# A change to a kernel

A Trainium2 kernel in raw Bass. Each change is traced through the code before it is run; then its result is given, and at the end why.

## The inputs

From the reference program:

~~~python
D_MODEL = 1024
BATCH = 1
SEQ = 512
DEPTH = 2
CHUNK = 64
Q_BLOCK = 128
N_A_LAYERS = DEPTH // 2
N_B_LAYERS = DEPTH - N_A_LAYERS
CONV_WIDTH = 31
D_FF = 4 * D_MODEL
N_HEADS = 8
QK_NOPE_DIM = 128
QK_ROPE_DIM = 64
QK_HEAD_DIM = QK_NOPE_DIM + QK_ROPE_DIM
V_HEAD_DIM = 128
Q_LORA_RANK = 384
KV_LORA_RANK = 256
ROPE_BASE = 10000.0
RMS_EPS = 1e-6
LN_EPS = 1e-5
DEPTH_2 = 1
DN_HEADS = 4
DN_HEAD_DIM = 128
DN_WIDTH = DN_HEADS * DN_HEAD_DIM
DN_QKV_WIDTH = 3 * DN_WIDTH
DN_CONV = 4
DN_CHUNK = 64
SWA_HEADS = 8
SWA_KV_HEADS = 2
SWA_HEAD_DIM = 64
SWA_GROUP = SWA_HEADS // SWA_KV_HEADS
SWA_WIDTH = SWA_HEADS * SWA_HEAD_DIM
SWA_KV_WIDTH = SWA_KV_HEADS * SWA_HEAD_DIM
WINDOW = 128
SWA_BLOCK = 128
REL_BUCKETS = 32
REL_MAX_DIST = 128
N_BRANCHES = 2
D_FF_2 = ((8 * D_MODEL // 3 + 255) // 256) * 256
D_IN = DN_QKV_WIDTH + DN_WIDTH + 2 * DN_HEADS + SWA_WIDTH + 2 * SWA_KV_WIDTH + N_BRANCHES * D_MODEL
EPS = 1e-6
_drawn_inputs = setup_inputs
def setup_inputs(seed=0):
    out = dict(first_inputs(seed))
    for name, value in second_inputs(seed + 1).items():
        if name != "x":
            out[name + "_2"] = value
    return out
def setup_inputs(seed=0):
    import zlib
    import numpy as np
    out = dict(_drawn_inputs(seed))
    spreads = {}
    factors = {'conv_b_pw1': 2.763,
     'conv_ln_b': 2.687,
     'mla_q_norm_g': 3.72,
     'attn_norm_2': 8.0,
     'dn_out_norm_2': 8.0,
     'swa_q_norm_2': 8.0,
     'swa_k_norm_2': 8.0,
     'swa_sinks_2': 200.0,
     'rel_bias_2': 23.291,
     'ffn_norm_2': 7.877}
    for name, (base, spread) in spreads.items():
        noise = np.random.default_rng([zlib.crc32(name.encode()), seed]).standard_normal(out[name].shape)
        drawn = base * np.exp(spread * noise) if base else spread * noise
        out[name] = __import__('jax').numpy.asarray(drawn.astype(out[name].dtype))
    for name, factor in factors.items():
        out[name] = (out[name] * factor).astype(out[name].dtype)
    return out
~~~

## The kernel

This version passes the check below. Parts that the changes do not touch are left out, as marked.

~~~python
import math
from contextlib import ExitStack
import concourse.bass as bass
from concourse import mybir
from concourse.alu_op_type import AluOpType as ALU
F32 = mybir.dt.float32
F32R = mybir.dt.float32r
ACT = mybir.ActivationFunctionType
AX_X = mybir.AxisListType.X
P = 128
SEQ = 512
TT = SEQ // P
D = 1024
DT = D // P
D_FF = 4096
FF_BLOCKS = D_FF // D
# ... lines 17 to 100 left out
def build(nc, A, out):
    ctx = ExitStack()
    with ctx:
# ... lines 104 to 115 left out
        Y = sb("Y", [P, DT, SEQ])
# ... lines 117 to 120 left out
        RS = sb("RS", [P, SEQ])
# ... lines 122 to 124 left out
        ps = ctx.enter_context(nc.psum_tensor("ps", [P, 8, SEQ], F32))
        SUMS, ROOT, SHIFT, REST_MEAN = 4, 5, 0, 3
# ... lines 127 to 155 left out
        dn_square = (E[:, 5, :], RS[:, :])
# ... lines 157 to 224 left out
        shift_summed, shift_ready, tile_shifted, products_shifted, rest_summed, rest_squared, var_ready, centred = map(
            sem, ("shift_summed", "shift_ready", "tile_shifted", "products_shifted", "rest_summed", "rest_squared", "var_ready",
                  "centred"))
        mean_ready, rest_centred = sem("mean_ready"), sem("rest_centred")
# ... lines 229 to 284 left out
        def rs_pair(tok=slice(0, SEQ)):
            return RS[:, tok].unsqueeze(1).to_broadcast([P, 2, tok.stop - tok.start])
# ... lines 287 to 301 left out
        def _(sp):
# ... lines 303 to 324 left out
            for c, n in runs(2, N_CHUNK, (START["pw2"] + 2, START["ffn_1"] + 4)
                              + tuple(range(START["ffn_0"] + 4, START["ffn_0"] + 5 + SW_H)) + tuple(range(START["side"] + 4, START["side"] + 13))):
                if START["side"] + 4 <= c < START["side"] + 12:
                    j = c - START["side"] - 4
                    emptied(sp, START["side"] + j)
                    sp.dma_start(branch_scratch.ap()[j], RS[:, :]).then_inc(branch_stored, 16)
# ... lines 331 to 365 left out
        def _(pool):
            def rest(c, h=0):
# ... lines 368 to 371 left out
                pool.tensor_tensor(wlo[:, p, 0:w], wraw[:, p, 0:w], whi[:, p, 0:w],
                                   ALU.subtract).then_inc(lo_ready, 1)
            def add_products(j, h=0):
                for i in range(1, POOL_TAPS):
# ... lines 376 to 378 left out
                    pool.tensor_tensor(pool_sum[j % 2], product[0] if i == 1 else pool_sum[j % 2], product[i],
                                       ALU.add).then_inc(products_added, 1)
# ... lines 381 to 389 left out
            def shift(j):
                pool.wait_ge(conv_ready, j + 1)
                pool.tensor_tensor(Y[:, j, :], Y[:, j, :], RS[:, :], ALU.subtract).then_inc(tile_shifted, 1)
# ... lines 393 to 399 left out
            pool.tensor_tensor(pool_sum[1], pool_sum[1], RS[:, :], ALU.subtract).then_inc(products_shifted, 1)
# ... lines 401 to 403 left out
            pool.wait_ge(mean_ready, 1)
            for j in range(DT // 2, DT):
                pool.tensor_tensor(Y[:, j, :], Y[:, j, :], RS[:, :], ALU.subtract).then_inc(rest_centred, 1)
            def out_rest():
# ... lines 408 to 411 left out
                pool.tensor_tensor(wlo[:, p, 0:CW // 2], wraw[:, p, 0:CW // 2], whi[:, p, 0:CW // 2],
                                   ALU.subtract).then_inc(out_lo, 1)
                pool.wait_ge(hi_ready, c + 1)
                pool.tensor_tensor(wlo[:, p, CW // 2:CW], wraw[:, p, CW // 2:CW], whi[:, p, CW // 2:CW],
                                   ALU.subtract).then_inc(lo_ready, 1)
# ... lines 417 to 433 left out
        def _(act):
# ... lines 435 to 439 left out
            def head(c, h=0):
# ... lines 441 to 447 left out
                act.activation(whi[:, p, 0:w], wraw[:, p, 0:w], ACT.Copy).then_inc(hi_ready, 1)
# ... lines 449 to 465 left out
            def split_heads(name, dst, n=8, j0=0):
                for j in range(j0, j0 + n):
                    act.wait_ge(root_read, READS0[name] + j + 1)
                    act.activation(dst(j), NT[:, (SPLIT0[name] + j) % 2, :], ACT.Copy).then_inc(split_hi, 1)
            def root_table():
                act.preload_act_table_set("natural_log_exp_and_others")
            def boundary(i):
# ... lines 473 to 481 left out
                def post_root_of(half):
                    act.wait_ge(post_summed, 2 * i + half + 1)
                    step(act.activation(POST[half], POST[half], ACT.Ln, scale=1.0 / D, bias=eps_rms))
                    act.activation(POST[half], POST[half], ACT.Exp, scale=-0.5).then_inc(post_root, 1)
                def high(s, j, half):
                    (name, at, hi, _), hi_sem, _, _ = pre_norms(i)[s]
                    act.wait_ge(resid_half, DT * i + DT // 2 * half + j // 2 + 1)
                    act.activation(hi[:, j, TOK[half]], resid[:, j, TOK[half]], ACT.Copy,
# ... lines 490 to 495 left out
                for m in range(2):
# ... lines 497 to 503 left out
                    if m == 0 and i == MIX0:
                        act.wait_ge(rel_summed, 1)
                        act.activation(rel_rows, ps[0:SW_H, 6, 0:RELW], ACT.Copy).then_inc(rel_copied, 1)
# ... lines 507 to 530 left out
            def pre_root_of(i):
                act.wait_ge(pre_summed, i + 1)
                sums = ps[:, PRE_SUMS[i], :]
                step(act.activation(sums, sums, ACT.Ln, scale=1.0 / D, bias=eps_rms))
                act.activation(RS[:, :], sums, ACT.Exp, scale=-0.5).then_inc(pre_root, 1)
# ... lines 536 to 543 left out
            def first_weights(c, half):
# ... lines 545 to 547 left out
                return act.activation(whi[:, c, w], wraw[:, c, w], ACT.Copy)
            first_weights(0, 0).then_inc(first_hi, 1)
            root("mix0_pre", D, eps_rms)
# ... lines 551 to 554 left out
            first_weights(1, 1).then_inc(hi_ready, 1)
            split_heads("mix0_pre", lambda j: xh[:, j, :], 2, 6)
            act.wait_ge(vecs_loaded, 16)
            act.wait_ge(ones_loaded, 16)
            act.preload_act_table_set("sigmoid_and_others")
            c0 = START["pw1"]
            def tap_weights(j, h=0):
                if not isinstance(h, int) or j + 2 * h >= 2:
                    act.wait_ge(pe_taps_done, h * 2 + (j - 1))
                for k in range(PE_TAPS):
                    ins = act.activation(diag[j % 2][k], ident, ACT.Copy, scale=tap(k, j, h))
                ins.then_inc(diag_ready, 1)
            def sigmoid(j, h=0):
                multiplied(act, c0 + j, h)
                bias_ = (vec("b_pw1", DT + 2 * h + j) if isinstance(h, int) else
                         PV[:, bass.ds(h * 2 + (VEC["b_pw1"] + DT + j), 1)])
                act.activation(SQ[:, j % 2, :], ps[:, 2 * (j % 2) + 1, :], ACT.Sigmoid,
                               bias=bias_).then_inc(gate_ready, 1)
            def conv_products(j, h=0):
                gated(act, j, h)
                for i in range(POOL_TAPS):
                    if i >= 4:
                        act.wait_ge(products_added, h * (2 * POOL_TAPS - 2) +
                                    (j * (POOL_TAPS - 1) + max(1, i - 4)))
                    elif i == 0 and not (isinstance(h, int) and j == 0):
                        act.wait_ge(products_added, h * (2 * POOL_TAPS - 2) + j * (POOL_TAPS - 1))
                    src = shifted(PE_TAPS + i, j, h)
                    act.activation(product[i].unsqueeze(1), src.unsqueeze(1) if isinstance(h, int) else src, ACT.Copy,
                                   scale=tap(PE_TAPS + i, j, h)).then_inc(products_scaled, 1)
            tap_weights(0)
            tap_weights(1)
            for i in range(LAST_TAPS):
                act.activation(last_diag[i], ident, ACT.Copy, scale=tap(PE_TAPS + POOL_TAPS + i, 1, DT // 2 - 1))
            sigmoid(0)
            head(c0 + 2)
            conv_products(0)
            sigmoid(1)
            head(c0 + 3)
            conv_products(1)
            with act.Fori(1, DT // 2 - 1) as h:
                for j in range(2):
                    tap_weights(j, h)
                    sigmoid(j, h)
                    head(c0 + j + 2, h)
                    conv_products(j, h)
            for j in range(2):
                tap_weights(j, DT // 2 - 1)
                if j:
                    act.wait_ge(shift_summed, 1)
                    step(act.activation(ps[:, SHIFT, :], ps[:, SHIFT, :], ACT.Copy, scale=1.0 / P))
                    act.activation(RS[:, :], ps[:, SHIFT, :], ACT.Copy).then_inc(shift_ready, 1)
                sigmoid(j, DT // 2 - 1)
                head(c0 + j + DT)
                conv_products(j, DT // 2 - 1)
            root_table()
            for j in range(DT):
                if j < DT - 1:
                    act.wait_ge(tile_shifted, j + 1)
                else:
                    act.wait_ge(conv_ready, DT)
                square("ln", Y[:, j, :], j)
            act.wait_ge(rest_summed, 1)
            act.activation(NT[:, 0, :], ps[:, REST_MEAN, :], ACT.Square, scale=1.0 / D).then_inc(rest_squared, 1)
            act.activation(RS[:, :], ps[:, REST_MEAN, :], ACT.Copy, scale=1.0 / D).then_inc(mean_ready, 1)
            act.wait_ge(var_ready, 1)
            step(act.activation(ps[:, ROOT, :], ps[:, SUMS, :], ACT.Ln, bias=eps_ln))
            act.activation(ps[:, ROOT, :], ps[:, ROOT, :], ACT.Exp, scale=-0.5).then_inc(root_ready, 1)
            base = SPLIT0["ln"]
            for j in range(DT):
                act.wait_ge(root_read, READS0["ln"] + j + 1)
                if j >= 2:
                    act.wait_ge(split_done, base + j - 1)
                step(act.activation(NT[:, (base + j) % 2, :], Y[:, j, :], ACT.Silu,
                                    scale=vec("ln_g", j), bias=vec("ln_b", j)))
                act.activation(hh[:, j, :], NT[:, (base + j) % 2, :], ACT.Copy).then_inc(split_hi, 1)
            root_table()
            c0 = START["pw2"]
            boundary(MIX0)
            def ffn(layer):
                c0 = START[f"ffn_{layer}"]
                def block_of(b, n=8):
                    for j in range(n):
                        c = c0 + j
                        p = c % 2
                        first = isinstance(b, int) and b == 0
                        if j < 4:
                            emptied(act, c, b * 4)
                            if first and j == 1:
                                head(c + 2)
                            if not isinstance(b, int) or 4 * b + j >= 2:
                                act.wait_ge(hidden_ready, b * 4 + (16 * layer + j - 1))
                            t = Z[:, 2 * p:2 * p + 2, :]
                            act.activation(hh[:, 2 * j:2 * j + 2, :], t, ACT.Square)
                            act.activation(Z[:, 4 + 2 * p:6 + 2 * p, :], t, ACT.Square).then_inc(hidden_sq, 1)
                        if not (first and j < 2):
                            head(c + 2, b * 4)
                head(c0 + 2)
                pre_root_of(2 * layer)
                block_of(0)
                with act.Fori(1, FF_BLOCKS - 1) as b:
                    block_of(b)
                block_of(FF_BLOCKS - 1, 4)
                boundary(2 * layer + 1)
            ffn(0)
            def copy_pair(c, dst):
                multiplied(act, c)
                act.activation(dst, ps[:, pair(c):pair(c) + 2, :], ACT.Copy).then_inc(pair_free[c % 2], 1)
            pre_root_of(FFN0)
            c0 = START["latent"]
            emptied(act, c0)
            for j in range(2):
                square("kv", E[:, j, :], j)
            head(c0 + 3)
            root("kv", KV_LORA, eps_rms)
            split_heads("kv", lambda j: xh[:, j, :], 2)
            emptied(act, c0 + 1)
            square("q", E[:, 3, :], 0)
            head(c0 + 4)
            emptied(act, c0 + 2)
            square("q", E[:, 4, :], 1)
            c = START["uk"]
            copy_pair(c, Z[:, 0:2, :])
            head(c + 2)
            square("q", E[:, 5, :], 2)
            copy_pair(c + 1, Z[:, 2:4, :])
            head(c + 3)
# ... lines 681 to 692 left out
            for m in range(4):
                c = START["uv"] + m
                multiplied(act, c)
                act.activation(V[:, :, m * 256:(m + 1) * 256],
                               ps[:, pair(c):pair(c) + 2, :].rearrange("p b (t n) -> p (b t) n", n=256),
                               ACT.Copy).then_inc(pair_free[c % 2], 1)
# ... lines 699 to 702 left out
            def attend(n_keys, scale, group, dst):
                def back(it):
# ... lines 705 to 708 left out
                    act.activation(SQ[:, it % 2, 0:nk], ps[:, TURN[it % 2], 0:nk], ACT.Copy).then_inc(probs_back, 1)
                def output(g):
                    act.wait_ge(pv_done, group * (g + 1))
                    act.activation(dst(g), ps[:, OUTPUT[g % 2], :], ACT.Copy).then_inc(split_hi, 1)
# ... lines 713 to 749 left out
            act.activation(sv_tok.rearrange("p (b t n) -> p b t n", t=2, n=P), sv_ba[:, :, :, 0:P],
                           ACT.Copy).then_inc(pair_free[c % 2], 1)
# ... lines 752 to 759 left out
            def decays():
                act.wait_ge(decay_summed, 1)
                act.activation(cols("cum"), ps[:, STAT, 0:16], ACT.Copy)
# ... lines 763 to 774 left out
            def unit_back(u):
# ... lines 776 to 778 left out
                act.activation(unit_halves(SQ[:, u % 2, :], u), unit_halves(ps[:, UNIT_TURN, :], u),
                               ACT.Copy).then_inc(probs_back, 1)
            def unit_output(j):
                act.wait_ge(pv_done, UNIT0 + 4 * (j + 1))
                act.activation(hh[:, 4 + j, :], ps[:, UNIT_OUT, :], ACT.Copy).then_inc(split_hi, 1)
            def z_copy(s):
# ... lines 785 to 789 left out
                act.activation(Z[:, s, :], ps[:, slot_bank(s), :], ACT.Copy).then_inc(
# ... lines 791 to 834 left out
            def copy_out(n):
                r = other_rows(n)
                act.wait_ge(o_ready, n + 1)
                act.activation(out_tile(n // 2)[r], by_head(ps[r, WS, :]), ACT.Copy).then_inc(o_copied, 1)
            def norm_out(t):
# ... lines 840 to 847 left out
                for h in range(DN_H):
                    ins = act.activation(out_tile(t)[:, h, :], out_tile(t)[:, h, :], ACT.Copy,
                                         scale=col("ba", DN_H * t + h))
                ins.then_inc(out_scaled, 1)
            def side_sigmoid(j):
                act.wait_ge(side_clamped, j + 1)
                step(act.activation(RS[:, :], RS[:, :], ACT.Exp, scale=-1.0))
                step(act.activation(RS[:, :], RS[:, :], ACT.Ln, bias=1.0))
                act.activation(RS[:, :], RS[:, :], ACT.Exp, scale=-1.0).then_inc(side_gated, 1)
            for t in range(TT):
# ... lines 858 to 867 left out
                for h in range(DN_H):
                    k, hp = DN_H * t + h, slice(h * P, (h + 1) * P)
                    act.activation(kbe[:, hp], ps[:, K_TOK, hp], ACT.Copy, scale=col("beta_exp", k))
                    act.activation(k_rev(t)[:, h, :], ps[:, K_TOK, hp], ACT.Copy, scale=col("rev_exp", k))
                    ins = act.activation(vb_u(t)[:, h, :], ps[:, V_TOK, hp], ACT.Copy, scale=col("beta", k))
# ... lines 873 to 876 left out
                act.activation(a_turn, ps[:, A_TURN, :], ACT.Copy).then_inc(at_ready, 1)
# ... lines 878 to 885 left out
                act.activation(state_w[par], by_head(ps[:, W_BANK, :]), ACT.Copy).then_inc(w_copied, 1)
                act.wait_ge(u_ready, t + 1)
                act.activation(vb_u(t), by_head(ps[:, U_BANK, :]), ACT.Copy).then_inc(u_copied, 1)
# ... lines 889 to 899 left out
            def out_weights():
# ... lines 901 to 903 left out
                act.activation(whi[:, p, 0:CW // 2], wraw[:, p, 0:CW // 2], ACT.Copy).then_inc(out_hi, 1)
                act.activation(whi[:, p, CW // 2:CW], wraw[:, p, CW // 2:CW], ACT.Copy).then_inc(hi_ready, 1)
            merge_gates(0)
            for i in range(DN_H):
                act.wait_ge(gated_ready, i + 1)
                act.activation(hh[:, 4 + i, :], ps[:, OUT_TURN + i, :], ACT.Copy).then_inc(split_hi, 1)
# ... lines 910 to 912 left out
            for m in range(4):
# ... lines 914 to 920 left out
                act.activation(xh[:, 2 * m:2 * m + 2, :], ps[:, pair(c):pair(c) + 2, :], ACT.Copy).then_inc(merged_hi, 1)
# ... lines 922 to 924 left out
            def out_boundary():
# ... lines 926 to 932 left out
                def high(j, half):
                    added(j // 2, half)
                    act.activation(hi[:, j, TOK[half]], resid[:, j, TOK[half]], ACT.Copy,
# ... lines 936 to 959 left out
            for c0, n, k0 in gated_blocks():
                for j in range(n):
# ... lines 962 to 968 left out
                    act.activation(in_form(c, hh[:, j, :]), value, ACT.Copy).then_inc(hidden_hi, 1)
# ... lines 970 to 973 left out
        def _(dve):
# ... lines 975 to 981 left out
            def norm_split(name, src, gain, hi, lo, n=8, between=None, ahead_of_last_low=None):
# ... lines 983 to 986 left out
                def rest(j):
                    dve.wait_ge(split_hi, base + j + 1)
                    dve.tensor_tensor(lo(j), NT[:, (base + j) % 2, :], hi(j), ALU.subtract).then_inc(split_done, 1)
# ... lines 990 to 1001 left out
            def weights_low(c):
# ... lines 1003 to 1006 left out
                dve.tensor_tensor(wlo[:, p, 0:w], wraw[:, p, 0:w], whi[:, p, 0:w], ALU.subtract).then_inc(lo_ready, 1)
            def boundary(i, full, evacuate):
# ... lines 1009 to 1019 left out
                def add(m, half):
                    dve.wait_ge(scaled, 2 * DT * i + DT * half + 2 * m + 2)
                    r = resid[:, 2 * m:2 * m + 2, TOK[half]]
                    dve.tensor_tensor(r, r, Y[:, 2 * m:2 * m + 2, TOK[half]], ALU.add).then_inc(resid_half, 1)
                def low(s, j, half):
                    (name, at, hi, lo), hi_sem, lo_sem, base = pre_norms(i)[s]
                    dve.wait_ge(hi_sem, base + DT * half + j + 1)
                    dve.scalar_tensor_tensor(out=lo[:, j, TOK[half]], in0=resid[:, j, TOK[half]], scalar=vec(name, at + j),
                                             in1=hi[:, j, TOK[half]], op0=ALU.mult,
                                             op1=ALU.subtract).then_inc(lo_sem, 1)
                for m in range(2):
# ... lines 1031 to 1035 left out
                    ins = dve.tensor_tensor(NT[:, m, :], SQ[:, 0, :], SQ[:, 1, :], ALU.add)
                    if m:
                        step(ins)
                        ins = dve.tensor_tensor(presum, NT[:, 0, :], NT[:, 1, :], ALU.add)
# ... lines 1040 to 1043 left out
                for n in range(2):
                    ins = dve.tensor_tensor(presum[:, TOK[0]], presum[:, TOK[0]], sq_half[:, n, :], ALU.add)
# ... lines 1046 to 1055 left out
                add(0, 0)
                add(1, 0)
# ... lines 1058 to 1062 left out
                add(2, 0)
# ... lines 1064 to 1068 left out
                add(3, 0)
# ... lines 1070 to 1076 left out
                for m in range(2):
                    scale(2 * m, 1)
                    scale(2 * m + 1, 1)
                    add(m, 1)
                for m in range(2):
# ... lines 1082 to 1085 left out
                    add(m + 2, 1)
# ... lines 1087 to 1091 left out
                for half in range(2):
                    dve.wait_ge(pre_sq, DT * i + DT // 2 * (half + 1))
                    for n in (4, 2, 1):
                        ins = dve.tensor_tensor(Z[:, 0:n, TOK[half]], Z[:, 0:n, TOK[half]], Z[:, n:2 * n, TOK[half]],
                                                ALU.add)
# ... lines 1097 to 1106 left out
            for m in range(1, DT // 2):
                dve.wait_ge(squares_ready, 2 * m + 2)
                step(dve.tensor_tensor(Y[:, 0:2, :], Y[:, 0:2, :], Y[:, 2 * m:2 * m + 2, :], ALU.add))
            dve.tensor_tensor(Y[:, 0, :], Y[:, 0, :], Y[:, 1, :], ALU.add).then_inc(squares_added, 1)
            dve.wait_ge(vecs_loaded, 16)
            def first_weights_low(c, w, ready, done):
                ready()
                dve.tensor_tensor(wlo[:, c, w], wraw[:, c, w], whi[:, c, w], ALU.subtract).then_inc(done, 1)
# ... lines 1115 to 1122 left out
            def gate(j, h=0):
# ... lines 1124 to 1129 left out
                dve.scalar_tensor_tensor(out=dst, in0=ps[:, 2 * at:2 * at + 1, :], scalar=bias_,
                                         in1=SQ[:, at:at + 1, :], op0=ALU.add, op1=ALU.mult).then_inc(pair_free[at], 1)
            def tap_add(j, h, chain, m, done, taps=DVE_TAPS, shifted_sum=False):
# ... lines 1133 to 1136 left out
                x = shifted(k, j, h)
                if isinstance(h, int):
                    x = x.unsqueeze(1)
                was = acc
                if m:
                    dve.wait_ge(taps_done, done)
                elif chain == 0:
                    dve.wait_ge(pe_taps_done, h * 2 + (j + 1))
                elif shifted_sum:
                    dve.wait_ge(products_shifted, 1)
                    was = pool_sum[at].unsqueeze(1)
                else:
                    dve.wait_ge(products_added, h * (2 * POOL_TAPS - 2) + (j + 1) * (POOL_TAPS - 1))
                    was = pool_sum[at].unsqueeze(1)
                last = chain and m == taps - even - 1
                dve.scalar_tensor_tensor(out=NT[:, at:at + 1, :] if last else acc, in0=x, scalar=tap(k, j, h), in1=was,
                                         op0=ALU.mult, op1=ALU.add).then_inc(taps_done, 1)
            def tile_sum(j, h, done):
                at = j % 2
                dve.wait_ge(taps_done, done)
                t = 2 * h + j if isinstance(h, int) else h * 2 + j
                summed = Y[:, t:t + 1, :] if isinstance(h, int) else Y[:, bass.ds(t, 1), :]
                b_dw = vec("b_dw", t) if isinstance(h, int) else PV[:, bass.ds(h * 2 + (VEC["b_dw"] + j), 1)]
                dve.scalar_tensor_tensor(out=summed, in0=ps[:, TAP_BANK[at]:TAP_BANK[at] + 1, :],
                                         in1=NT[:, at:at + 1, :], op0=ALU.add, op1=ALU.add,
                                         scalar=b_dw).then_inc(conv_ready, 1)
            def end_and_begin(j, h, n):
                for m in range(HALF_CHAIN):
                    tap_add(j - 1, h, 1, HALF_CHAIN + m, n + (2 * m - 1))
                    tap_add(j, h, 0, m, n + 2 * m)
                tile_sum(j - 1, h, n + (2 * HALF_CHAIN - 1))
            def middle(j, h, n, first, last):
                for m in range(first, last):
                    tap_add(j, h, 1, m, n + (2 * m - 1))
                    tap_add(j, h, 0, HALF_CHAIN + m, n + 2 * m)
            gate(0)
            evens = 2 * HALF_CHAIN - 1
            for m in range(evens):
                tap_add(0, 0, 0, m, m)
            gate(1)
            for m in range(HALF_CHAIN):
                tap_add(0, 0, 1, m, evens + m)
            tap_add(0, 0, 0, evens, evens)
            begun = 3 * HALF_CHAIN
            with dve.Fori(0, DT // 2 - 1) as h:
                for j in range(1, 3):
                    n = h * (2 * DVE_TAPS) + (begun + (j - 1) * DVE_TAPS)
                    end_and_begin(j, h, n)
                    middle(j, h, n + 2 * HALF_CHAIN, 0, 1)
                    gate(j + 1, h)
                    middle(j, h, n + 2 * HALF_CHAIN, 1, HALF_CHAIN)
            j, h, left = 1, DT // 2 - 1, DVE_TAPS - LAST_TAPS
            n = begun + (DT - 2) * DVE_TAPS
            for m in range(HALF_CHAIN):
                tap_add(0, h, 1, HALF_CHAIN + m, n + m - (m == 0))
            n += HALF_CHAIN
            tile_sum(0, h, n)
            tap_add(1, h, 0, 0, n, left)
            for m in range(left // 2):
                tap_add(1, h, 0, m + 1, n + max(2 * m, 1), left)
                tap_add(1, h, 1, m, n + 2 * m + 1, left, True)
            tile_sum(1, h, n + left)
# ... lines 1199 to 1210 stand in the diff
                if j < DT:
                    if j < DT // 2:
                        dve.wait_ge(centred, j + 1)
                    else:
                        dve.wait_ge(rest_centred, j - DT // 2 + 1)
                    dve.tensor_tensor(Y[:, j, :], Y[:, j, :], ps[:, ROOT, :], ALU.mult).then_inc(root_read, 1)
                    if j == 0:
                        centre(DT // 2 - 1)
                if j >= 1:
                    dve.wait_ge(split_hi, SPLIT0["ln"] + j)
                    dve.tensor_tensor(hl[:, j - 1, :], NT[:, (SPLIT0["ln"] + j - 1) % 2, :], hh[:, j - 1, :],
                                      ALU.subtract).then_inc(split_done, 1)
            def out_of(m, half, c):
                return Y[:, 2 * m:2 * m + 2, TOK[half]], half_bank(c, half)
            def mix_boundary(i):
                def full(m):
                    c = LAST[i] - 3 + m
                    if i == MIX0:
                        for n in range(2):
                            ins = dve.tensor_scalar(Y[:, 2 * m + n, :], ps[:, pair(c) + n, :], vec("b_pw2", 2 * m + n),
                                                    None, ALU.add)
                        return ins
                    return dve.tensor_copy(Y[:, 2 * m:2 * m + 2, :], ps[:, pair(c):pair(c) + 2, :])
                def half_of(m, half):
                    c = LAST[i] - 3 + m
                    if i == MIX0:
                        for n in range(2):
                            ins = dve.tensor_scalar(Y[:, 2 * m + n, TOK[half]], half_bank(c, half)[:, n, :],
                                                    vec("b_pw2", 2 * m + n), None, ALU.add)
                        return ins
                    y, x = out_of(m, half, c)
                    return dve.tensor_copy(y, x)
                boundary(i, full, half_of)
            def ffn(layer):
                c0 = START[f"ffn_{layer}"]
                def block_of(b, n=8):
                    for j in range(n):
                        c = c0 + j
                        p = c % 2
                        multiplied(dve, c, b * 4)
                        if j < 4:
                            t = Z[:, 2 * p:2 * p + 2, :]
                            if isinstance(b, int) and b == 0 and j < 2:
                                for half in range(2):
                                    ins = dve.scalar_tensor_tensor(out=t[:, :, TOK[half]], in0=half_bank(c, half),
                                                                   scalar=0.0, in1=rs_pair(TOK[half]), op0=ALU.max,
                                                                   op1=ALU.mult)
                            else:
                                ins = dve.scalar_tensor_tensor(out=t, in0=ps[:, 2 * p:2 * p + 2, :], scalar=0.0,
                                                               in1=rs_pair(), op0=ALU.max, op1=ALU.mult)
                            ins.then_inc(pair_free[p], 1)
                            dve.wait_ge(hidden_sq, b * 4 + (16 * layer + j + 1))
                            dve.tensor_tensor(hl[:, 2 * j:2 * j + 2, :], Z[:, 4 + 2 * p:6 + 2 * p, :],
                                              hh[:, 2 * j:2 * j + 2, :], ALU.subtract).then_inc(hidden_ready, 1)
                        else:
                            y = Y[:, 2 * (j - 4):2 * (j - 4) + 2, :]
                            if isinstance(b, int) and b == 0:
                                ins = dve.tensor_copy(y, ps[:, 2 * p:2 * p + 2, :])
                            else:
                                ins = dve.tensor_tensor(y, y, ps[:, 2 * p:2 * p + 2, :], ALU.add)
                            ins.then_inc(pair_free[p], 1)
                def full(m):
                    c = c0 + 28 + m
                    y, x = Y[:, 2 * m:2 * m + 2, :], ps[:, pair(c):pair(c) + 2, :]
                    return dve.tensor_tensor(y, y, x, ALU.add)
                def half_of(m, half):
                    y, x = out_of(m, half, c0 + 28 + m)
                    return dve.tensor_tensor(y, y, x, ALU.add)
                dve.wait_ge(pre_root, 2 * layer + 1)
                block_of(0)
                with dve.Fori(1, FF_BLOCKS - 1) as b:
# ... lines 1282 to 1309 left out
            def rope(r, src, dsts):
# ... lines 1311 to 1313 left out
                for n, (dst, p) in enumerate(dsts):
                    ins = dve.tensor_tensor(dst, NT[p, 0, :], NT[p, 1, :], ALU.add)
# ... lines 1316 to 1322 left out
            def attend(n_keys, group, name):
                def output(g):
                    dve.wait_ge(split_hi, SPLIT0[name] + g + 1)
                    dve.tensor_tensor(hl[:, g, :], ps[:, OUTPUT[g % 2], :], hh[:, g, :],
                                      ALU.subtract).then_inc(split_done, 1)
# ... lines 1328 to 1388 left out
            def unit_begin(u):
# ... lines 1390 to 1392 left out
                step(dve.scalar_tensor_tensor(out=scores, in0=scores, scalar=SW_D ** -0.5,
                                              in1=bias[:, 2 * j:2 * j + 2, 2 * P - unit_keys(u):2 * P],
                                              op0=ALU.mult, op1=ALU.add))
# ... lines 1396 to 1400 left out
            def unit_finish(u):
                dve.wait_ge(probs_ready, UNIT0 + u + 1)
                for h in range(2):
                    ins = dve.tensor_scalar(unit_col("row_sum", u, h), unit_col("row_sum", u, h),
                                            unit_col("sink_exp", u, h), None, ALU.add)
# ... lines 1406 to 1412 left out
            def unit_low(j):
                dve.wait_ge(split_hi, SPLIT0["swa"] + j + 1)
                dve.tensor_tensor(hl[:, 4 + j, :], ps[:, UNIT_OUT, :], hh[:, 4 + j, :],
                                  ALU.subtract).then_inc(split_done, 1)
            def dn_tap(s, back):
# ... lines 1418 to 1420 left out
                if back:
                    dve.wait_ge(dn_taps_done, 3 * s + back)
                    ins = dve.scalar_tensor_tensor(out=dst, in0=src, scalar=w, in1=dst, op0=ALU.mult, op1=ALU.add)
# ... lines 1424 to 1442 left out
            dve.tensor_tensor(by_bank("dt_in"), sv_ba[:, :, :, P + DN_H:P + 2 * DN_H],
                              cols("dt_bias").unsqueeze(1).unsqueeze(1).to_broadcast([P, 2, 2, DN_H]),
                              ALU.add).then_inc(softplus_in, 1)
# ... lines 1446 to 1450 left out
            for s in range(1, SLOTS):
# ... lines 1452 to 1459 left out
                if s == 1:
                    dve.wait_ge(softplus_out, 1)
                    step(dve.scalar_tensor_tensor(out=soft_sum, in0=cols("dt_in"), scalar=0.0, in1=soft_sum,
                                                  op0=ALU.max, op1=ALU.add))
# ... lines 1464 to 1484 left out
            def new_values(n):
# ... lines 1486 to 1489 left out
                dve.tensor_tensor(by_head(v_new[n % 2][r, :]), vb_u(n // 2)[r], by_head(ps[r, WS, :]),
                                  ALU.subtract).then_inc(new_ready, 1)
            def new_state(n):
                dve.wait_ge(sum_ready, n + 1)
                for h in range(DN_H):
                    hp = slice(h * P, (h + 1) * P)
                    ins = dve.scalar_tensor_tensor(out=state[:, hp], in0=state[:, hp],
                                                   scalar=col("state_decay", n // 2 % 2 * 8 + 2 * h + n % 2),
                                                   in1=ps[:, STATE, hp], op0=ALU.mult, op1=ALU.add)
# ... lines 1499 to 1505 left out
            def clamp_gate(j):
# ... lines 1507 to 1509 left out
                dve.tensor_scalar(RS[:, :], ps[:, SIDE_GATE, :], -80.0, None, ALU.max).then_inc(side_clamped, 1)
            def branch_term(j):
# ... lines 1512 to 1514 left out
                dve.tensor_tensor(RS[:, :], ps[:, SIDE_TERM, :], RS[:, :], ALU.mult).then_inc(pair_free[c % 2], 1)
            for t in range(TT):
# ... lines 1517 to 1522 left out
                for h in range(DN_H):
                    hp = slice(h * P, (h + 1) * P)
                    dve.scalar_tensor_tensor(out=a_mat[:, hp], in0=ps[:, ROWS, hp], scalar=col("cum", DN_H * t + h),
                                             in1=const("decay_mask"), op0=ALU.subtract, op1=ALU.add)
                    ins = dve.scalar_tensor_tensor(out=qk[par][:, hp], in0=ps[:, ROWS, hp],
                                                   scalar=col("cum", DN_H * t + h), in1=const("decay_mask_t"),
                                                   op0=ALU.subtract, op1=ALU.add)
# ... lines 1530 to 1546 left out
                dve.tensor_tensor(Y[:, 6:8, 0:HALF].rearrange("p g (h n) -> p g h n", n=P),
                                  ident.unsqueeze(1).unsqueeze(1).to_broadcast([P, 2, 2, P]),
                                  level_mask.rearrange("p (g h n) -> p g h n", g=2, n=P), ALU.subtract)
# ... lines 1550 to 1552 left out
                dve.tensor_tensor(Y[:, 6:8, HALF:SEQ].rearrange("p g (h n) -> p g h n", n=P),
                                  ident.unsqueeze(1).unsqueeze(1).to_broadcast([P, 2, 2, P]),
                                  turn_mask.rearrange("p (g h n) -> p g h n", g=2, n=P), ALU.subtract).then_inc(level_t, 2)
# ... lines 1556 to 1558 left out
                for lv in range(1, 6):
# ... lines 1560 to 1567 left out
                    for g in range(2):
                        dve.wait_ge(level_qr, 10 * t + 2 * lv + g - 1)
                        part = slice(0 if lv < 5 else HALF, SEQ)
                        dve.tensor_tensor(inverse[g][:, part], inverse[g][:, part], ps[:, LEVEL_QR[g], part],
                                          ALU.subtract).then_inc(level_t, 1)
# ... lines 1573 to 1587 left out
            def gated_rest(i):
                dve.wait_ge(split_hi, SPLIT0["dn"] + i + 1)
                dve.tensor_tensor(hl[:, 4 + i, :], ps[:, OUT_TURN + i, :], hh[:, 4 + i, :],
                                  ALU.subtract).then_inc(split_done, 1)
# ... lines 1592 to 1600 left out
            for m in range(4):
# ... lines 1602 to 1607 left out
                dve.tensor_tensor(term, term, branch_pair[m], ALU.add).then_inc(merged_ready, 1)
                dve.wait_ge(merged_hi, m + 1)
                dve.tensor_tensor(xl[:, 2 * m:2 * m + 2, :], term, xh[:, 2 * m:2 * m + 2, :],
                                  ALU.subtract).then_inc(pair_free[p], 1)
            def add_output(c, m):
                multiplied(dve, c)
                r = resid[:, 2 * m:2 * m + 2, :]
                dve.tensor_tensor(r, r, ps[:, pair(c):pair(c) + 2, :], ALU.add).then_inc(pair_free[c % 2], 1)
            def out_boundary():
                last = LAST[OUT]
                (name, at, hi, lo), hi_sem, lo_sem, base = pre_norms(OUT)[0]
                def add_half(m, half):
# ... lines 1620 to 1625 left out
                    dve.tensor_tensor(r, r, half_bank(c, half), ALU.add).then_inc(
                        pair_free[c % 2] if half else resid_half, 1)
                def low(j, half):
                    dve.wait_ge(hi_sem, base + DT * half + j + 1)
                    dve.scalar_tensor_tensor(out=lo[:, j, TOK[half]], in0=resid[:, j, TOK[half]], scalar=vec(name, at + j),
                                             in1=hi[:, j, TOK[half]], op0=ALU.mult,
                                             op1=ALU.subtract).then_inc(lo_sem, 1)
# ... lines 1633 to 1645 left out
                for half in range(2):
                    dve.wait_ge(pre_sq, DT * OUT + 4 + 2 * half)
                    for n in (4, 2, 1):
                        ins = dve.tensor_tensor(Z[:, 0:n, TOK[half]], Z[:, 0:n, TOK[half]], Z[:, n:2 * n, TOK[half]],
                                                ALU.add)
# ... lines 1651 to 1655 left out
            for c0, n, k0 in gated_blocks():
                for j in range(n):
                    c = c0 + j
                    gate, value = gate_and_value(c)
                    root, scaled_value = in_form(c, RS[:, :]), in_form(c, Z[:, 2 + c % 2, :])
# ... lines 1661 to 1668 left out
                    dve.tensor_tensor(in_form(c, hl[:, j, :]), value, in_form(c, hh[:, j, :]),
                                      ALU.subtract).then_inc(pair_free[c % 2], 1)
# ... lines 1671 to 1673 left out
        def _(pe):
# ... lines 1675 to 1764 left out
                    project_half(last + 2, half, hi, lo, second=sets[1][0][2:] if two else None,
                                 second_need=need(1, half) if two else None,
                                 midway=((1, 0), pre_sums) if half and not two else None)
                return pre_sums
            def operand(name):
                return lambda k: pe.wait_ge(split_done, SPLIT0[name] + k + 1)
            def project_tokens(c, k_tiles, n_out, need=None, hooks={}):
                start_chunk(c)
                p = c % 2
                per_bank = 2
                for t in range(TT):
                    dst = ps[:, 2 * p + t // per_bank, (t % per_bank) * n_out:(t % per_bank + 1) * n_out]
                    if t in hooks:
                        hooks[t]()
                    for k in range(k_tiles):
                        if need and t == 0:
                            need(k)
                        for q, (xt, wt) in enumerate(((xh, whi), (xh, wlo), (xl, whi))):
                            ins = pe.matmul(dst, xt[:, k, t * P:(t + 1) * P], wt[:, p, k * n_out:(k + 1) * n_out],
                                            start=k == 0 and q == 0, stop=k == k_tiles - 1 and q == 2)
                ins.then_inc(chunk_done, 1)
            pe.wait_ge(ones_loaded, 16)
            pe.wait_ge(squares_added, 1)
            pe.matmul(ps[:, SUMS, :], ones, Y[:, 0, :], start=True, stop=True).then_inc(squares_summed, DT)
            c0 = START["pw1"]
            ready = operand("mix0_pre")
            def first_need(k):
                if k == 0:
                    pe.wait_ge(first_lo, 1)
                if k == DT // 2:
                    pe.wait_ge(lo_ready, 1)
                ready(k)
            project(c0, xh, xl, need=first_need, start=False)
            def taps(j, h=0, more=0):
                at = j % 2
                pe.wait_ge(diag_ready, h * 2 + (j + 1))
                gated(pe, j, h)
                if 2 * h + j >= 2:
                    pe.wait_ge(conv_ready, 2 * h + j - 1)
                weights = [(k, diag[at][k]) for k in range(PE_TAPS)]
                weights += [(PE_TAPS + POOL_TAPS + i, last_diag[i]) for i in range(more)]
                for n, (k, w) in enumerate(weights):
                    ins = pe.matmul(ps[:, TAP_BANK[at], :], w, shifted(k, j, h), start=n == 0,
                                    stop=n == len(weights) - 1)
                ins.then_inc(pe_taps_done, 1)
            def shift_sums():
                pe.wait_ge(conv_ready, 1)
                pe.matmul(ps[:, SHIFT, :], ones, Y[:, 0, :], start=True, stop=True).then_inc(shift_summed, 1)
            for j in range(DT - 1):
                project(c0 + 1 + j, xh, xl, hooks={(0, 4): lambda: taps(j % 2, j // 2),
                                                   (1, 2): shift_sums if j == DT - 2 else lambda: None})
            taps(1, DT // 2 - 1, LAST_TAPS)
            pe.wait_ge(pair_free[1], DT // 2)
            def rest_sum(j):
                if j < DT - 1:
                    pe.wait_ge(tile_shifted, j + 1)
                else:
                    pe.wait_ge(conv_ready, DT)
                return pe.matmul(ps[:, REST_MEAN, :], ones, Y[:, j, :], start=j == 0, stop=j == DT - 1)
            def rest_square(j):
# ... lines 1825 to 1837 stand in the diff
            project(c0, hh, hl, need=operand("ln"))
            def distance_bias():
                pe.wait_ge(rows_loaded, 64)
                pe.wait_ge(rel_ones, 1)
                pe.wait_ge(onehot_loaded, 16)
                pe.matmul(ps[0:SW_H, 6, 0:RELW], small[0:BUCKETS + 1, COLS["rel"][0]:COLS["rel"][1]], onehot, start=True,
                          stop=True).then_inc(rel_summed, 1)
            project(c0 + 1, hh, hl, hooks={(0, 2): distance_bias})
            boundary(MIX0, hh, hl)
            def ffn(layer):
                c0 = START[f"ffn_{layer}"]
                def block_of(b, first=0, n=8):
                    for j in range(first, 4):
                        project(c0 + j, xh, xl, b * 4)
                    for j in range(4, n):
                        project(c0 + j, hh, hl, b * 4, need=(lambda k: pe.wait_ge(
                            hidden_ready, b * 4 + (16 * layer + k // 2 + 1)) if k % 2 == 0 else None)
                            if j == 4 else None)
                block_of(0, 2)
                with pe.Fori(1, FF_BLOCKS - 1) as b:
                    block_of(b)
                block_of(FF_BLOCKS - 1, 0, 6)
                return boundary(2 * layer + 1, hh, hl)
            latent_sums = ffn(0)
            c = START["latent"]
            pe.wait_ge(lo_ready, c + 3)
            project(c + 2, hh, hl, hooks={(0, 4): latent_sums, (1, 2): lambda: stats("kv")}, start=False,
                    bank=LATENT_BANK)
            def turn_rope(r):
                if r == 0:
                    emptied(pe, START["uq"])
                if r == 2:
                    emptied(pe, START["uq"] + 1)
                if r >= 1:
                    pe.wait_ge(roped, r)
                pe.matmul(ps[:, 6 + (r + 1) % 2, :], rotate, SQ[:, r, :] if r < 2 else rope_raw[:, r - 2, :],
                          start=True, stop=True).then_inc(rotated, 1)
            for m in range(4):
                project(START["uk"] + m, xh, xl, k_tiles=2, need=operand("kv") if m == 0 else None)
                if m == 1:
                    stats("q")
                    emptied(pe, c + 2)
                    pe.wait_ge(tables_loaded, 16)
                    pe.matmul(ps[:, 6, :], rotate, E[:, 2, :], start=True, stop=True).then_inc(rotated, 1)
            turns = {2: {(0, 1): lambda: turn_rope(0), (1, 1): lambda: turn_rope(1)},
                     3: {(1, 0): lambda: turn_rope(2)}, 4: {(0, 2): lambda: turn_rope(3)}}
            for m in range(6):
                project(START["uq"] + m, xh, xl, k_tiles=3, k0=2, need=operand("q") if m == 0 else None,
                        hooks=turns.get(m, {}))
            for m in range(4):
                project_tokens(START["uv"] + m, 2, 256)
            for m in range(2):
                emptied(pe, START["wo"] - 1 - m)
            pe.wait_ge(roped, 5)
            pe.wait_ge(root_ready, STAGE_NO["q"] + 1)
            pe.wait_ge(root_read, READS0["q"] + 3)
            def attend(n_keys, group, name, score, values):
                def scores(it):
                    if it >= 4:
                        pe.wait_ge(probs_scaled, it - 3)
# ... lines 1898 to 2227 left out
def pack(inputs):
# ... lines 2229 to 2238 left out
    for j in range(8):
        put(c + j, beside(w[:, j * P:(j + 1) * P], w[:, D + j * P:D + (j + 1) * P]))
# ... lines 2241 to 2244 left out
    for layer in range(2):
        c = START[f"ffn_{layer}"]
        w1, w2 = a["w_ff1"][layer], a["w_ff2"][layer]
        for b in range(FF_BLOCKS):
            for j in range(4):
                put(c + 8 * b + j, w1[:, b * D + j * 256:b * D + (j + 1) * 256])
                put(c + 8 * b + 4 + j, w2[b * D:(b + 1) * D, j * 256:(j + 1) * 256])
# ... lines 2252 to 2270 left out
    for j in range(DT):
        g = 2824 + D + j * P
# ... lines 2273 to 2339 left out
def kernel(**inputs):
# ... lines 2341 to 2349 left out
    return np.ascontiguousarray(got.transpose(2, 1, 0).reshape(1, SEQ, D))
~~~

## The check

Each version is built for the chip and then run in the instruction-level simulator with its race detector on. The run must end, and the outputs must be finite and agree with the reference within bounds. A version can fail by a data race, a semaphore race, a deadlock, NaN or inf, wrong values, a read of memory that it has not written, or a refusal by the build. The simulator fills memory that was never written with NaN and refuses most reads of bytes that still belong to an earlier tile. The race detector takes semaphore waits and drains, with what follows from them, as order. Queue order serves between TensorE's matmuls and transposes, except in the row-tile case below; on another engine it does not order a compute instruction's write after an earlier compute instruction's read, whatever the distance. It also counts as data races, when nothing orders them, two engines on one PSUM bank and 32-partition quadrant, reads included; two matmuls from different row tiles of one tiling mode into one bank and quadrant; and two Pool instructions in which different Q7 cores both read or both write the same 16 partitions, the cores being counted from each operand's start partition. A wait on an engine's compute instruction covers its earlier compute instructions. Most reads of SBUF or PSUM bytes last written under another tensor's name are refused, padding included.

## Change 1, to the kernel above

~~~diff
--- before.py
+++ after.py
@@ -1199,12 +1199,13 @@
             def centre(j):
                 dve.scalar_tensor_tensor(out=Y[:, j, :], in0=ps[:, REST_MEAN, :], scalar=-1.0 / D, in1=Y[:, j, :],
                                          op0=ALU.mult, op1=ALU.add).then_inc(centred, 1)
+            dve.wait_ge(rest_summed, 1)
+            centre(0)
             dve.wait_ge(rest_squared, 1)
             dve.wait_ge(squares_summed, SQUARES0["ln"] + DT)
             dve.scalar_tensor_tensor(out=ps[:, SUMS, :], in0=ps[:, SUMS, :], scalar=1.0 / D, in1=NT[:, 0, :],
                                      op0=ALU.mult, op1=ALU.subtract).then_inc(var_ready, 1)
-            dve.wait_ge(mean_ready, 1)
-            for j in range(DT // 2 - 1):
+            for j in range(1, DT // 2 - 1):
                 centre(j)
             take_root("ln")
             for j in range(DT + 1):
@@ -1825,13 +1826,14 @@
                 at = SQUARES0["ln"] + j
                 pe.wait_ge(squares_ready, at + 1)
                 pe.matmul(ps[:, SUMS, :], ones, SQ[:, at % 2, :], start=j == 0, stop=j == DT - 1).then_inc(squares_summed, 1)
-            for j in range(DT - 2):
+            for j in range(3):
                 rest_sum(j)
             pe.wait_ge(conv_ready, DT - 1)
-            for j in range(DT - 2):
+            for j in range(3):
                 rest_square(j)
-            rest_sum(DT - 2)
-            rest_square(DT - 2)
+            for j in range(3, DT - 1):
+                rest_sum(j)
+                rest_square(j)
             rest_sum(DT - 1).then_inc(rest_summed, 1)
             rest_square(DT - 1)
             c0 = START["pw2"]
~~~

### Trace

1. The diff, hunk by hunk.
- Hunk 1 (DVE): adds `dve.wait_ge(rest_summed, 1)` and `centre(0)` ahead of `dve.wait_ge(rest_squared, 1)`. Removes `dve.wait_ge(mean_ready, 1)`. The loop `range(DT // 2 - 1)` becomes `range(1, 3)`. It touches `ps[:, REST_MEAN, :]` (bank 3), `Y[:, 0..2, :]`, and the semaphores `rest_summed`, `rest_squared`, `mean_ready`, `centred`.
- Hunk 2 (PE): reorders `rest_sum` and `rest_square`. The first two loops shrink from 6 trips to 3, and j = 3..6 alternate sum and square. It touches bank 3, bank 4 (`SUMS`), `Y[:, j, :]`, `SQ[:, at % 2, :]`, and the semaphores `tile_shifted`, `conv_ready`, `squares_ready`, `squares_summed`, `rest_summed`.

2. Accesses to bank 3 around the change. `SUMS, ROOT, SHIFT, REST_MEAN = 4, 5, 0, 3`.
- PE writes: `pe.matmul(ps[:, REST_MEAN, :], ones, Y[:, j, :], start=j == 0, stop=j == DT - 1)` for j = 0..7. The last one carries `rest_summed`, which goes to 1.
- ACT waits `act.wait_ge(rest_summed, 1)`, then reads the bank twice. Read A1 is `act.activation(NT[:, 0, :], ps[:, REST_MEAN, :], ACT.Square, ...).then_inc(rest_squared, 1)`. Read A2 is `act.activation(RS[:, :], ps[:, REST_MEAN, :], ACT.Copy, ...).then_inc(mean_ready, 1)`.
- DVE reads in `centre(j)`: `in0=ps[:, REST_MEAN, :]`, all 128 partitions, 512 fp32, the whole 2 KiB bank in all four quadrants.
Before the change every `centre` stood behind `dve.wait_ge(mean_ready, 1)`, which comes from A2 and covers A1 as an earlier ACT instruction. That line is the one removed.

3. The new `centre(0)` against PE. It waits for `rest_summed >= 1`, raised by the completion of `rest_sum(7)`. The Trainium skill, "TensorE: Matmul & The Clock Gate", states that matmuls start and end in program order, so sums 0..6 are complete too. The PE writes to bank 3 are ordered before the read by `dve.wait_ge(rest_summed, 1)`. The following `rest_square(7)` writes bank 4, a different bank.

4. The new `centre(0)` against ACT on bank 3. Is it ordered with A1 and A2?
- `centre(0)` after A1? Its only new wait is `rest_summed`. The wait `dve.wait_ge(rest_squared, 1)` stands after `centre(0)`. The DVE waits before it (`taps_done`, `pe_taps_done`, `products_shifted`) all precede `conv_ready` = 8, which `rest_sum(7)` needs, so they cannot cover A1.
- `centre(0)` before A1? ACT's waits ahead of A1 are `tile_shifted`, `conv_ready` = 8, those inside `square`, and `rest_summed`. `centred` is waited on only by DVE among the printed lines (`dve.wait_ge(centred, j + 1)`). `conv_ready` = 8 comes from `tile_sum(1, h, n + left)`, which precedes `centre(0)`.
Both engines are released by the same increment and read the same bank and quadrants. The Trainium skill, "PSUM — Partial Sum Buffer", states that a ScalarE read with a VectorE read on one bank and quadrant collides, and the check counts two engines on one bank and quadrant as a race, reads included. Finding: `centre(0)` is unordered against A1 and A2 on bank 3.

5. `centre(0)` as a writer of `Y[:, 0, :]`. Who read that tile earlier?
- PE `rest_sum(0)` and `shift_sums`: both precede `rest_sum(7)` on PE, so `rest_summed` covers them.
- Pool `shift(0)` writes it and raises `tile_shifted` to 1. `rest_sum(0)` waits for that value, so it is ordered through PE.
- ACT `square("ln", Y[:, 0, :], 0)` reads it. The body of `square` is left out. `rest_square(0)` waits for `squares_ready` at `at + 1`, and it is issued before `rest_sum(7)` in the new order, so the chain `squares_ready`, PE, `rest_summed` orders this read before the write, given that `square` raises that semaphore on its read.
No second race is shown on `Y[:, 0, :]`.

6. The loop `for j in range(1, 3)`: `centre(1)`, `centre(2)`. They follow `dve.wait_ge(rest_squared, 1)`, which covers A1 only, and `dve.wait_ge(squares_summed, SQUARES0["ln"] + DT)`, which covers ACT's eight squares through PE. A2 comes after A1 on ACT and signals only `mean_ready`, which DVE no longer waits for. On ACT, the next wait after A2 is `act.wait_ge(var_ready, 1)`, so nothing places A2 after the centres either. Finding: `centre(1)` and `centre(2)` are unordered against A2 on bank 3, a second race from the removed line. Their writes to `Y[:, 1..2, :]` are behind the `squares_summed` wait, which follows every square's read.

7. `centre(3)` and the counts. `centre(DT // 2 - 1)` is issued at j == 0 after `take_root("ln")`, whose body is left out. `centred` still counts 1, 2, 3, 4 for tiles 0, 1, 2, 3 in that order, matching `dve.wait_ge(centred, j + 1)` for j = 0..3. `mean_ready` keeps its one increment and Pool's `pool.wait_ge(mean_ready, 1)`. `rest_summed` has one increment and now two waiters at 1, so no wait can be met by a different increment.

8. Hunk 2, run by hand. New PE order: S0 S1 S2, wait `conv_ready` 7, Q0 Q1 Q2, S3 Q3 S4 Q4 S5 Q5 S6 Q6, S7, Q7 (S is `rest_sum`, Q is `rest_square`).
- Each j = 0..7 appears once in each group, ascending. `start` is on S0 and Q0, `stop` on S7 and Q7.
- The groups sit in banks 3 and 4, so Q0's `start` clears only the bits of bank 4 and the sum in bank 3 keeps accumulating at S3.
- Q0 still follows `pe.wait_ge(conv_ready, DT - 1)`, so whatever DVE access to bank 4 that wait guards stays ordered.
- `squares_summed` rises by 1 per Q in the same order and reaches `SQUARES0["ln"] + 8` at Q7.

9. Can the new PE order deadlock? Q3 needs square 3 from ACT, which needs `tile_shifted` 4, the value S3 has just waited for, and at most the release of its `SQ` slot by Q1, already issued. Q6 needs square 6: `tile_shifted` 7 and Q4. S4 needs `tile_shifted` 5 from Pool's `shift(4)`, whose printed wait is `conv_ready` 5, below the 7 already passed. S7 needs `conv_ready` 8 from DVE's last `tile_sum`, which depends on `pe_taps_done` from `taps(1, DT // 2 - 1, LAST_TAPS)`, issued before S0, and on Pool's `products_shifted`. Pool's call order in lines 393 to 403 is left out. DVE's new wait on `rest_summed` stands after that `tile_sum`, so it closes no cycle. No cycle shows in the printed lines.

10. Legality and space. `centre(0)` is the same instruction form, with one PSUM input and one SBUF input, fp32. No buffer or semaphore is added, so the build has nothing new to refuse.

11. Weighing. The build should succeed and the run should reach the layer-norm stage, since step 9 shows no cycle. The first fault met is that of step 4: `centre(0)` on DVE and A1 on ACT both read PSUM bank 3 with only the shared `rest_summed` wait ahead of them. The lack of order holds on every schedule. Second in rank is step 6, `centre(1)` and `centre(2)` against A2, from the removed `mean_ready` wait. The simulated values would be unaffected, as these are reads. The forecast is a data race, a PSUM bank conflict on bank 3.

Verdict before the run: it fails with a data race (chance of passing: 3 in 100).

### Result

The version failed with a data race.

~~~text
PsumBankConflict: PSUM bank conflict (core 0): Activation READ(ps) and the earlier DVE READ(ps) both use PSUM bank 3, partitions 0-31, and nothing orders them: the earlier instruction is DVE instruction #199 and engine Activation is only synchronized with DVE instructions through #198.
Prior Instruction I-4262 : DVE TensorScalarPtr wait:S[rest_summed]>=1 out=[dt.float32@Y_set:[[4096, 128], [1, 512]]] in=[dt.float32@ps_set+1536:[[4096, 128], [1, 512]], -0.0009765625, dt.float32@Y_set:[[4096, 128], [1, 512]]] op0=AluOpType.mult reverse0=False op1=AluOpType.add reverse1=False apply_transpose=False is_tensor_scalar_addr=False is_scalar_tensor_tensor=True is_tensor_tensor_scan=False negate_second_output=False  update:S[centred]++1
Current Instruction I-1489 : ACT Activation wait:S[rest_summed]>=1 out=[dt.float32@NT_set:[[1024, 128], [1, 512]]] in=[dt.float32@ps_set+1536:[[4096, 128], [1, 512]], 0, 0.0009765625, 0] func=ActivationFunctionType.Square  update:S[rest_squared]++1
~~~

## Trying a fix

Step 4 found it: DVE #199 is `centre(0)`, I-4262, and I-1489 is A1, both released by `rest_summed` onto bank 3. Step 6's A2 race shares the cause. DVE must wait for A2's `mean_ready`, which covers both ACT reads and still lets `centre(0)` precede the variance.

~~~diff
--- before.py
+++ after.py
@@ -1200,5 +1200,5 @@
                 dve.scalar_tensor_tensor(out=Y[:, j, :], in0=ps[:, REST_MEAN, :], scalar=-1.0 / D, in1=Y[:, j, :],
                                          op0=ALU.mult, op1=ALU.add).then_inc(centred, 1)
-            dve.wait_ge(rest_summed, 1)
+            dve.wait_ge(mean_ready, 1)
             centre(0)
             dve.wait_ge(rest_squared, 1)
~~~

`mean_ready` comes from A2, which follows A1 on ACT, and ACT has waited for `rest_summed`. Thus the matmuls, both ACT reads and the square of tile 0 all precede `centre(0)`, and `centre(1)` and `centre(2)` are covered too. ACT needs nothing from DVE between `rest_summed` and `mean_ready`, so no cycle arises, and no count changes. What remains is the PE reordering, which the race may have hidden; steps 8 and 9 hold on the printed lines. Chance of passing: 94 in 100.

The patched version passed the check.

The pass confirms the whole patched version, PE reordering included; neither hunk was run alone, and it was not run on a chip. The patch cures the fault: `mean_ready` puts every `centre` behind both ACT reads. It gives up the overlap of `centre(0)` with those reads, but keeps it ahead of the variance. `dve.wait_ge(rest_squared, 1)` now adds no order, since A1 precedes A2.

## Why change 1 failed

The rule is the check's: two engines on one PSUM bank and 32-partition quadrant need an order, reads included. A wait that both readers share orders each after the matmul, not one reader against the other. Before the change, `dve.wait_ge(mean_ready, 1)` kept every `centre` behind both ACT reads.

A chip would be harmed where the reads overlap (not run): the Trainium skill, "PSUM — Partial Sum Buffer", reports that a ScalarE read with a VectorE read on one bank and quadrant raises `PSUM_COLLISION` and mostly returns wrong data.

The trace in hindsight. Step 4 decided it, naming the pair that the message reports. Step 5 rested on the left-out body of `square` raising `squares_ready`; step 7 on the left-out `take_root("ln")`; step 9 on Pool's left-out call order. The failing run reached `rest_summed` = 1, so the build accepted the kernel and the new PE order closes no cycle up to `rest_sum(DT - 1)`. The patched version keeps that PE order and passed, which settles the doubt of step 9 for the check. It does not test the chain of step 5: its wait on `mean_ready` comes from ACT and covers ACT's squares directly. The failing run bears step 5 out, since `centre(0)` wrote `Y[:, 0, :]` there with no race reported on it. Step 6's race was not reached, and the patch closes it together with the first.

To carry over. When a VectorE read of a PSUM bank is moved earlier onto the semaphore of the matmul that fills it, list the ScalarE reads of that bank released by the same increment: a shared wait orders each reader after the matmul, not the readers against each other. For a removed wait, list every later access to that bank that stood behind it.
